# A change to a kernel

A Trainium2 kernel in raw Bass. Each change is traced through the code before it is run; then its result is given, and at the end why.

## The inputs

From the reference program:

~~~python
D_MODEL = 1024
BATCH = 1
SEQ = 256
DEPTH = 2
CHUNK = 64
N_A_LAYERS = DEPTH // 2
N_B_LAYERS = DEPTH - N_A_LAYERS
MIX_WIDTH = D_MODEL
MEM_TOKENS = 256
MEM_HEADS = 4
MEM_WIDTH = D_MODEL // 4
MEM_HEAD_DIM = MEM_WIDTH // MEM_HEADS
A_WIDTH = MIX_WIDTH - MEM_WIDTH
A_HEADS = 4
A_HEAD_DIM = A_WIDTH // A_HEADS
A_CONV = 4
B_HEAD_DIM = 64
B_HEADS = A_WIDTH // B_HEAD_DIM
B_WIDTH = B_HEADS * B_HEAD_DIM
BAND_CHUNKS = 9
BAND = BAND_CHUNKS * CHUNK
KV_PAD = BAND - CHUNK
MAX_REL = 128
REL_SIZE = MAX_REL + CHUNK
D_FF = ((8 * D_MODEL // 3 + 127) // 128) * 128
FFN_CONV = 3
A_IN = 4 * A_WIDTH + 2 * A_HEADS + MEM_WIDTH
B_IN = B_WIDTH + MEM_WIDTH
EPS = 1e-6
D_FF_2 = 2816
N_NORMS = 6
HEAD_DIM = 64
CONV_CH = 512
CONV_K = 31
SWA_HQ = 8
SWA_HKV = 2
SWA_G = SWA_HQ // SWA_HKV
WINDOW = 128
BLK = 128
FOX_H = 16
AB_IN = 2 * CONV_CH + SWA_HQ * HEAD_DIM + 2 * SWA_HKV * HEAD_DIM
AB_OUT = CONV_CH + SWA_HQ * HEAD_DIM
FOX_IN = 3 * FOX_H * HEAD_DIM + FOX_H
NEG = -1e30
def setup_inputs(seed=0):
    out = dict(first_inputs(seed))
    for name, value in second_inputs(seed + 1).items():
        if name != "x":
            out[name + "_2"] = value
    return out
def setup_inputs(seed=0):
    import zlib
    import numpy as np
    out = dict(_drawn_inputs(seed))
    spreads = {}
    factors = {'a_conv_b': 5.126, 'ffn_conv_b': 3.146, 'conv_ln_b_2': 3.628}
    for name, (base, spread) in spreads.items():
        noise = np.random.default_rng([zlib.crc32(name.encode()), seed]).standard_normal(out[name].shape)
        drawn = base * np.exp(spread * noise) if base else spread * noise
        out[name] = __import__('jax').numpy.asarray(drawn.astype(out[name].dtype))
    for name, factor in factors.items():
        out[name] = (out[name] * factor).astype(out[name].dtype)
    return out
~~~

## The kernel

This version passes the check below. Parts that the changes do not touch are left out, as marked.

~~~python
from contextlib import ExitStack
import concourse.bass as bass
from concourse import mybir
F32 = mybir.dt.float32
F32R = mybir.dt.float32r
BF16 = mybir.dt.bfloat16
ALU = mybir.AluOpType
ACT = mybir.ActivationFunctionType
AXX = mybir.AxisListType.X
P = 128
D = 1024
NCH = D // P
SEQ = 256
NTB = SEQ // P
HALF = 512
RING = 10
SLOTE = 1056
# ... lines 18 to 23 left out
A_WIDTH = 768
A_HEADS = 4
A_DH = A_WIDTH // A_HEADS
ACH = A_WIDTH // P
VA = A_DH + 1
DH = 64
B_HEADS = 12
REL = 192
CHUNK = 64
MEM_HEADS = 4
# ... lines 34 to 41 left out
CAUSAL = 3 * P
GATES = 2 * A_HEADS
# ... lines 44 to 53 stand in the diff
    GROUPS[("ffn", f)] = (FFN_AT[f], 4, 512)
def gate_slots(f, s):
    return FFN_AT[f] + 4 + 6 * (s - 1)
def down_slots(f, s):
# ... lines 58 to 74 stand in the diff
POST = 4
FINAL = EV[1]
FREED = {}
def count_releases():
    n = 0
    for name in ORDER:
# ... lines 81 to 85 left out
        if name[0] == "ffn":
            for s in range(1, STEPS):
                for part in range(2):
                    t = gate_slots(name[1], s) + 2 * part
# ... lines 90 to 100 stand in the diff
            [down_slots(name, s) + k for s in range(STEPS) for k in range(2)]
        for t in slots[:-1]:
# ... lines 103 to 112 left out
C_MIX, C_FFN, C_KV, C_FINAL, C_ACW, C_ACB, C_AHG = 0, 16, 32, 40, 48, 96, 108
C_NG2, C_LNG, C_LNB = 128, 224, 228
# ... lines 115 to 123 stand in the diff
    while left:
        n = min(left, P - at % P)
        out.append((at // P, at % P, n))
        at, left = at + n, left - n
    return out
# ... lines 129 to 139 stand in the diff
    return [(0, 256), (256, 512)] if kind.startswith("mem") else [(0, P), (P, CAUSAL)]
def build(nc, x, mem, norm_mix_g, norm_ffn_g, a_w_in, a_gate_b, a_conv_w, a_conv_b, a_head_g, a_w_out,
          kv_norm_g, w_kv, b_w_in, b_rel_bias, b_w_out, mem_w_kv, ffn_w_up, ffn_conv_w, ffn_conv_b,
# ... lines 143 to 146 left out
    with ctx:
# ... lines 148 to 152 left out
        with nc.sbuf_tensor("raw", [P, RING, SLOTE], F32) as raw:
# ... lines 154 to 156 left out
        act_parts = sb("act_parts", [P, 2, NCH, SEQ], F32R)
        with nc.sbuf_tensor("tk", [P, NTB, HALF], F32) as tk:
            pass
        hid_even = sb("hid_even", [P, 2, 2, SEQ], F32R)
        hid_odd = sb("hid_odd", [P, 2, 2, SEQ], F32R)
        rstd = sb("rstd", [P, SEQ])
        with nc.sbuf_tensor("post_g", [P, D], F32) as post_g:
            pass
        mem_out = sb("mem_out", [P, 2, MCH, SEQ], F32R)
        qk = sb("qk", [P, 16, SEQ])
# ... lines 167 to 173 left out
        ident = sb("ident", [P, P])
        mean_c = sb("mean_c", [P, P])
        turn8 = sb("turn8", [P, P])
# ... lines 177 to 196 left out
        rx = sb("rx", [P, NTB])
# ... lines 198 to 200 left out
        with nc.sbuf_tensor("rowf", [FOX_H, 2, CAUSAL], F32R) as rowf:
            pass
        misc = sb("misc", [P, 4 * CAUSAL])
        with nc.sbuf_tensor("aux", [P, B_HEADS * CAUSAL], F32) as aux:
# ... lines 205 to 214 left out
        relb = aux[:, :].rearrange("p (h k) -> p h k", h=B_HEADS)
# ... lines 216 to 226 left out
        qm = qk[:, 14:16, :]
        sqv = tk[:, :, :].rearrange("p b (c t) -> p (b c) t", c=2)
        rstd_c = qk[:, 5, :]
        def diag(j):
            if j < 16:
                return qk[:, 8 + j // 2, j % 2 * P:(j % 2 + 1) * P]
            if j < 30:
                at = (j - 16) // 7 * D + P + (j - 16) % 7 * P
# ... lines 235 to 245 left out
        def act_part(part, c, b):
            return act_parts[:, part, c, b * P:(b + 1) * P]
# ... lines 248 to 251 left out
        rstd2 = rstd[:, :].rearrange("p (a t) -> p a t", a=1).to_broadcast([P, 2, SEQ])
        def hid_whole(s, part):
            return (hid_odd if s % 2 else hid_even)[:, part, :, :]
        def hid_part(s, b, part):
            return hid_whole(s, part)[:, :, b * P:(b + 1) * P]
# ... lines 257 to 263 stand in the diff
            return 4 * NARROW if t in NARROW_SLOTS else 2 * HALF
        two = [ctx.enter_context(nc.psum_tensor(f"two{j}", [P, 1024], F32)) for j in range(4)]
        bank = [two[j // 2][:, j % 2 * 512:(j % 2 + 1) * 512] for j in range(8)]
        acc = [[bank[0], bank[1]], [bank[2], bank[3]]]
# ... lines 268 to 272 left out
        place, before = {}, {}
        for phase, ways in WAYS.items():
# ... lines 275 to 278 left out
        landed = [sem(f"landed{r}") for r in range(RING)]
        hi_done = sem("hi_done")
        lo_done = sem("lo_done")
        w_tm = sem("w_tm")
        w_dn = sem("w_dn")
        pj_full = [sem(f"pj_full{b}") for b in range(NTB)]
        pj_free = [sem(f"pj_free{b}") for b in range(NTB)]
        t_full = [sem(f"t_full{b}") for b in range(NTB)]
        t_free = [sem(f"t_free{b}") for b in range(NTB)]
        acc_full = sem("acc_full")
        xt_full = sem("xt_full")
        ah = sem("ah")
        al = sem("al")
# ... lines 292 to 302 left out
        fp_full = sem("fp_full")
        fp_taken = sem("fp_taken")
        rstd_ps = sem("rstd_ps")
# ... lines 306 to 338 left out
        h_olo = sem("h_olo")
# ... lines 340 to 386 left out
        def cols(c0, c=0, n=1):
            return par[:, c0 + c:c0 + c + n]
        @block.sync
        def _(sp):
            def slot_free(t):
                if t < RING:
                    return
                kind, n = FREED[t - RING]
                sp.wait_ge({"tm": w_tm, "pj": pj_full[1], "gu": gu_full, "fp": fp_full, "dn": w_dn, "acc": acc_full}[kind], n)
            def by_rows(w):
                return w.rearrange("(k p) n -> p k n", p=P)
            def group(name, w, n0):
                a, ns, n = GROUPS[name]
                k, v = NCH // ns, by_rows(w)
                for i in range(ns):
                    slot_free(a + i)
                    sp.dma_start(raw[:, (a + i) % RING, 0:k * n].rearrange("p (k n) -> p k n", k=k),
                                 v[:, i * k:(i + 1) * k, n0:n0 + n]).then_inc(landed[(a + i) % RING], 16)
# ... lines 405 to 448 left out
            def load_relb():
                sp.wait_ge(acc_full, 4 * EV["a"] + 4)
                sp.wait_ge(tab_out, 16)
                sp.dma_start(relb[:, :, 0:P],
                             bass.AP(tensor=tab_dram.tensor, offset=P, ap=[[1, P], [512, B_HEADS], [1, P]])).then_inc(relb_in, 16)
# ... lines 454 to 463 stand in the diff
            for name, n0 in (("ABG", 512), ("ABU", 0), ("ABQ", 1024), ("ABK", 1536)):
                group(name, ab_w_in_2[0], n0)
            out_rows("swa", ab_w_out_2[0])
            def swap_keys():
                for b in range(NTB):
                    sp.wait_ge(t_free[b], TI["ABK"] + 1)
                sp.dma_start(kswap[0:64, :], qk[64:128, 4, :]).then_inc(kswap_in, 16)
                sp.dma_start(kswap[64:128, :], qk[0:64, 4, :]).then_inc(kswap_in, 16)
            swap_keys()
            ffn(3, ffn_w_gate_2[0, 1], 0, ffn_w_up_2[0, 1], 0, ffn_w_down_2[0, 1])
# ... lines 474 to 488 stand in the diff
                for half in range(2):
                    sp.wait_ge(x_upd, 4 * EV[5] + 2 * b + half + 1)
                    sp.dma_start(out[0, b * P:(b + 1) * P, half * HALF:(half + 1) * HALF],
                                 x_tok[:, b, half * HALF:(half + 1) * HALF]).then_inc(stored, 16)
            sp.wait_ge(stored, 16 * 4)
        @block.gpsimd
        def _(pool):
# ... lines 496 to 545 left out
            for h in range(A_HEADS):
                pool.wait_ge(ml_e, h + 1)
                ev = e_sb[:, h % 2, :].rearrange("p (a k) -> p a k", a=3)[:, 0:3:2, :]
                nc.gpsimd.affine_select(out=ev, in_=ev, compare_op=ALU.is_ge, fill=0.0, base=0,
# ... lines 550 to 563 stand in the diff
                    pool.wait_ge(h_max, PAIR0["swa"] + n - 1)
                for half in range(2):
                    slope = 2.0 ** (-8.0 * (2 * n + half + 1) / SWA_HQ)
                    nc.gpsimd.tensor_scalar(swab[:, n % 2, half * CAUSAL:(half + 1) * CAUSAL], dist[:, :],
                                            -slope * DH ** 0.5, None, ALU.mult).then_inc(swab_ready, 1)
# ... lines 569 to 587 left out
        def _(act):
            split = [0]
            def splits(upto):
                while split[0] <= min(upto, SLOTS - 1):
                    t = split[0]
                    act.wait_ge(landed[t % RING], LANDED[t])
                    n = slot_size(t)
                    nc.scalar.copy(w_hi[:, t % RING, 0:n], raw[:, t % RING, 0:n]).then_inc(hi_done, 1)
                    split[0] += 1
# ... lines 597 to 621 left out
            def normed_hi(key, b):
                idx, inst, ni, col = NORMS[key]
                for half in range(2):
                    act.wait_ge(xt_full, 4 * idx + 2 * b + half + 1)
                    for c in range(4 * half, 4 * half + 4):
                        nc.scalar.activation(act_part(0, c, b), acc[b][half][:, c % 4 * P:(c % 4 + 1) * P], ACT.Copy,
                                             scale=cols(col, c)).then_inc(ah, 1)
# ... lines 629 to 646 left out
            def rx_ready(key, b):
                act.wait_ge(rx_done, 2 * NORMS[key][2] + b + 1)
            def whole(name, b):
                act.wait_ge(pj_full[b], GI[name] + 1)
# ... lines 651 to 701 left out
            def to_tk(name, key, b, n=HALF, at=0):
                whole(name, b)
                rx_ready(key, b)
                return nc.scalar.activation(tk[:, b, 0:n], pj[b][:, at:at + n], ACT.Copy, scale=rx[:, b:b + 1])
            def to_values(b, at, lo, n):
                return nc.scalar.activation(vtok[:, b, at:at + n], pj[b][:, lo:lo + n], ACT.Copy, scale=rx[:, b:b + 1])
            def turned(name, dst, b, n):
                act.wait_ge(t_full[b], TI[name] + 1)
                nc.scalar.copy(dst, tb[b][:, 0:n * P].rearrange("p (k t) -> p k t", k=n)).then_inc(t_free[b], 1)
# ... lines 711 to 726 left out
            def pt_copy(phase, n):
                kind, _, _ = PAIRS[phase][n]
                g, w = PAIR0[phase] + n, width(kind)
                act.wait_ge(h_pt, g + 1)
                if g >= 2:
                    act.wait_ge(h_o, g - 1)
                nc.scalar.copy(pt_sb[:, g % 2, :].rearrange("p (a n) -> p a n", a=2)[:, :, 0:w],
                               place[g][:, :].rearrange("p (a n) -> p a n", a=2)[:, :, 0:w]).then_inc(h_ptc, 1)
            def o_hi(phase, n):
                g, (kind, _, c) = PAIR0[phase] + n, PAIRS[phase][n]
                act.wait_ge(h_o, g + 1)
                nc.scalar.copy(out_whole(kind, c, 0), place[g][:, 0:SEQ]).then_inc(h_ohi, 1)
# ... lines 739 to 816 left out
            exps("a_mem", 0)
# ... lines 818 to 824 left out
            exps("a_mem", 1)
# ... lines 826 to 873 left out
            for b in range(NTB):
                for c in range(ACH):
                    if c % 4 == 0:
                        act.wait_ge(ml_t, 2 * b + c // 4 + 1)
                    nc.scalar.activation(act_part(0, c, b), hm_turned(b, c), ACT.Copy, scale=cols(C_AHG, c)).then_inc(ml_yhi, 1)
            splits(45)
# ... lines 880 to 907 stand in the diff
            arrive(EV[1], 2, ACT.Silu)
            ffn(2, False)
# ... lines 910 to 975 left out
                exps("fox", 2 * m)
# ... lines 977 to 979 left out
                exps("fox", 2 * m + 1)
# ... lines 981 to 993 left out
        def _(dve):
            chain = [0]
            split = [0]
            def step(ins):
                chain[0] += 1
                ins.then_inc(dve_step, 1)
                dve.wait_ge(dve_step, chain[0])
            def splits(upto):
                while split[0] <= min(upto, SLOTS - 1):
                    t = split[0]
                    dve.wait_ge(hi_done, t + 1)
                    r, n = t % RING, slot_size(t)
                    nc.vector.tensor_tensor(w_lo[:, r, 0:n], raw[:, r, 0:n], w_hi[:, r, 0:n], ALU.subtract).then_inc(lo_done, 1)
                    split[0] += 1
# ... lines 1008 to 1010 left out
            def rx_ready(key, b):
                dve.wait_ge(rx_done, 2 * NORMS[key][2] + b + 1)
            def normed_lo(key, b):
                idx, inst, ni, col = NORMS[key]
                for half in range(2):
                    dve.wait_ge(ah, 16 * inst + 8 * b + 4 * half + 4)
                    for c in range(4 * half, 4 * half + 4):
                        nc.vector.scalar_tensor_tensor(out=act_part(1, c, b), in0=acc[b][half][:, c % 4 * P:(c % 4 + 1) * P],
                                                       scalar=cols(col, c), in1=act_part(0, c, b), op0=ALU.mult,
                                                       op1=ALU.subtract).then_inc(al, 1)
# ... lines 1021 to 1130 left out
            def turned(name, dst, b, at, n):
                dve.wait_ge(t_full[b], TI[name] + 1)
                return nc.vector.tensor_copy(dst[:, :, b * P:(b + 1) * P],
                                             tb[b][:, at * P:(at + n) * P].rearrange("p (k t) -> p k t", k=n))
# ... lines 1135 to 1181 left out
            def o_lo(phase, n):
                g, (kind, _, c) = PAIR0[phase] + n, PAIRS[phase][n]
                dve.wait_ge(h_ohi, g + 1)
                nc.vector.tensor_tensor(out_whole(kind, c, 1), place[g][:, 0:SEQ], out_whole(kind, c, 0), ALU.subtract).then_inc(h_olo, 1)
# ... lines 1186 to 1348 left out
            for b in range(NTB):
                for c in range(ACH):
                    if c % 4 == 0:
                        dve.wait_ge(ml_yhi, ACH * b + min(c + 4, ACH))
                    nc.vector.scalar_tensor_tensor(out=act_part(1, c, b), in0=hm_turned(b, c), scalar=cols(C_AHG, c),
                                                   in1=act_part(0, c, b), op0=ALU.mult, op1=ALU.subtract).then_inc(ml_ylo, 1)
            splits(45)
# ... lines 1356 to 1378 stand in the diff
            arrive(EV[1], 2)
            ffn(2, False)
            arrive(EV[2], "swa")
            def take_u(b):
                dve.wait_ge(pj_full[b], GI["ABU"] + 1)
# ... lines 1384 to 1387 left out
            def tap(c, j):
                src = apad[:, c, j:j + SEQ]
# ... lines 1390 to 1446 left out
            def f_sums():
                dve.wait_ge(gates_c, 2)
                nc.vector.tensor_scalar(c_sb[:, :, :], st[:, 64:64 + NTB * FOX_H].rearrange("p (b h) -> p b h", b=2), DH ** 0.5,
                                        None, ALU.mult).then_inc(gates_a, 1)
            def f_rows():
                dve.wait_ge(gates_t, 2)
                nc.vector.tensor_copy(pick[:, :], ident[0:FOX_H, 0:FOX_H])
                step(nc.vector.tensor_scalar(rowc[:, :], st[0:FOX_H, SEQ:2 * SEQ], -1.0, None, ALU.mult))
                nc.vector.tensor_copy(rowf[:, 0, 0:P], rowc[:, 0:P])
# ... lines 1456 to 1465 stand in the diff
            take_fvb(0)
            splits(430)
# ... lines 1468 to 1470 left out
            sigmoid_end(2, FOX_H, 0)
            splits(432)
# ... lines 1473 to 1481 stand in the diff
                    o_lo("fox", 2 * m - 2)
                splits(t + 6)
                scores("fox", 2 * m)
                if m:
# ... lines 1486 to 1499 stand in the diff
            arrive(EV["fox"], 5)
            ffn(5, False)
# ... lines 1502 to 1504 left out
        def _(pe):
            def mm(dst, a, w, start, stop):
                return nc.tensor.matmul(dst, a, w, start=start, stop=stop, skip_group_check=True)
            def slot_ready(t):
                pe.wait_ge(lo_done, t + 1)
            def whole_slot(t, k):
                n = slot_size(t) // k
                return [w[:, t % RING, 0:k * n].rearrange("p (k n) -> p k n", k=k) for w in (w_hi, w_lo)]
            def project(name, b):
# ... lines 1514 to 1517 left out
                for k in range(NCH):
# ... lines 1519 to 1521 left out
                    hi, lo = whole_slot(t, per)
# ... lines 1523 to 1549 left out
            def turn(name, b, n, src=None):
                pe.wait_ge(pj_free[b], GI[name] + 1)
                if TI[name]:
                    pe.wait_ge(t_free[b], TI[name])
                src = tk[:, b, :] if src is None else src
                for c in range(n):
                    ins = nc.tensor.transpose(tb[b][:, c * P:(c + 1) * P], src[:, c * P:(c + 1) * P], ident[:, :])
                ins.then_inc(t_full[b], 1)
            def turn_x(key, b):
                idx = NORMS[key][0]
                for half in range(2):
# ... lines 1561 to 1565 left out
                        pe.wait_ge(x_upd, 4 * (idx - 2) + 2 * b + half + 1)
                    for c in range(4):
# ... lines 1568 to 1579 stand in the diff
                def gate_or_up(s, part):
                    n, dst = later(f, s), gate_up(s, part)
                    if s >= 3:
                        pe.wait_ge(ff_hid if part else ff_raw, n - 2)
                    elif s == 2:
                        pe.wait_ge(t_free[part], TI[("ffn", f)] + 1)
                    else:
                        pe.wait_ge(pj_free[part], GI[("ffn", f)] + 1)
                    for i in range(2):
                        t = gate_slots(f, s) + 2 * part + i
                        slot_ready(t)
                        hi, lo = whole_slot(t, 4)
# ... lines 1592 to 1599 left out
                def down(s, b):
# ... lines 1601 to 1606 left out
                    for half in range(2):
                        for k in range(2):
                            t = down_slots(f, s) + k
                            slot_ready(t)
                            hi, lo = whole_slot(t, 2)
# ... lines 1612 to 1616 left out
                            if end:
                                ins.then_inc(acc_full, 1)
                            elif b and half:
                                ins.then_inc(w_dn, 1)
# ... lines 1621 to 1627 stand in the diff
                gate_or_up(1, 1)
                for s in range(1, LAST):
# ... lines 1630 to 1637 left out
            def out_chunk(phase, ready, i, b):
                first, order, _ = OUT[phase]
                c, t = order[i], first + i
# ... lines 1641 to 1647 stand in the diff
                    mm(acc[b][half], a_hi, hi[:, half, :], i == 0, False)
                    mm(acc[b][half], a_hi, lo[:, half, :], False, False)
                    ins = mm(acc[b][half], a_lo, hi[:, half, :], False, end)
                    if end:
                        ins.then_inc(acc_full, 1)
                if b and not end:
                    ins.then_inc(w_dn, 1)
            def project_out(phase, ready, between=None):
# ... lines 1656 to 1682 left out
            def scores(phase, n):
                kind, h0, _ = PAIRS[phase][n]
                g = PAIR0[phase] + n
                if before[g]:
                    pe.wait_ge(h_olo, before[g])
                for half in range(2):
                    h = h0 + half
                    q, k = head_qk(kind, h)
                    dst = place[g][:, half * 512:(half + 1) * 512]
                    if kind == "fox":
# ... lines 1693 to 1704 stand in the diff
                g = PAIR0[phase] + n
                pe.wait_ge(h_p, g + 1)
# ... lines 1707 to 1713 left out
            def values(phase, n):
# ... lines 1715 to 1717 left out
                for half in range(2):
                    dst = place[g][DH * half:DH * (half + 1), :]
                    pt = pt_sb[:, g % 2, half * 512:(half + 1) * 512]
                    nc.tensor.matmul(dst[:, 0:SEQ], head_v(kind, h0 + half, 0), pt[:, 0:SEQ], start=True, stop=False,
                                     skip_group_check=True)
# ... lines 1723 to 1726 left out
            def attention(phase, between=None):
# ... lines 1728 to 1742 left out
            def all_taken(name, last_turn):
                for b in range(NTB):
                    pe.wait_ge(pj_free[b], GI[name] + 1)
                    pe.wait_ge(t_free[b], TI[last_turn] + 1)
# ... lines 1747 to 1860 left out
            def a_ready(c, b):
                if c < ACH:
# ... lines 1863 to 1906 stand in the diff
                    ins = nc.tensor.matmul(bank[i][:, 0:SEQ], diag(j), apad[:, PE_CHUNKS[i], j:j + SEQ], start=j == 0,
                                           stop=j == CONV_K - 1, skip_group_check=True)
# ... lines 1909 to 1951 left out
            def swa_ready(c, b):
                if c < CCH:
                    pe.wait_ge(cv_lo, c + 1)
                else:
                    pe.wait_ge(h_olo, PAIR0["swa"] + c - CCH + 1)
# ... lines 1957 to 1959 left out
            def f_turn():
                pe.wait_ge(gates_a, 2)
# ... lines 1962 to 1991 stand in the diff
            project("FVA", 1)
            fox_part(0, 0, 0)
# ... lines 1994 to 2055 left out
~~~

## The check

Each version is built for the chip and then run in the instruction-level simulator with its race detector on. The run must end, and the outputs must be finite and agree with the reference within bounds. A version can fail by a data race, a semaphore race, a deadlock, NaN or inf, wrong values, a read of memory that it has not written, or a refusal by the build. The simulator fills memory that was never written with NaN and refuses most reads of bytes that still belong to an earlier tile.

## Change 1, to the kernel above

~~~diff
--- before.py
+++ after.py
@@ -44,10 +44,11 @@
 NARROW = 264
 GROUPS = {"M0": (0, 4, 512), "M1": (4, 4, 512), "GQ": (8, 2, NARROW), "VO0": (10, 4, 512), "VO1": (14, 4, 512),
           "QK0": (18, 4, 512), "QK1": (22, 4, 512), "QK2": (26, 4, 512), "VO2": (30, 4, 512),
-          "KV0": (108, 4, 512), "KV1": (112, 4, 512), "KV2": (116, 4, 512), "BIN0": (120, 4, 512), "BIN1": (124, 4, 512),
+          "VA": (108, 4, 512), "VB": (126, 2, 256),
           "ABG": (268, 4, 512), "ABU": (272, 4, 512), "ABQ": (276, 4, 512), "ABK": (280, 2, 256),
           "FV0": (422, 4, 512), "FVB": (426, 2, NARROW), "FVA": (428, 2, NARROW)}
 FOX_PAIRS = 430
+BAND_PARTS = {"QM": 112, "Q0": 114, "Q1": 116, "Q2": 118, "K0": 120, "K1": 122, "K2": 124}
 FFN_AT = [42, 136, 202, 290, 356, 454]
 SLOTS = 520
 for f in range(6):
@@ -58,17 +59,21 @@
     return gate_slots(f, s + 1) + 4 if s < LAST else FFN_AT[f] + 64
 def fox_slots(m, part):
     return FOX_PAIRS + 4 * m + 2 * part
-SPREAD = [0, 1, 2, 3, 4, "fox", 5]
+PARTS = {"VA": list(BAND_PARTS.items()),
+         "FVA": [(("fox", m, part), fox_slots(m, part)) for m in range(4) for part in range(2)]}
+PART_AT = dict(PARTS["VA"] + PARTS["FVA"])
+PI = {name: n for n, name in enumerate(PART_AT)}
+SPREAD = [0, "kv", 1, 2, 3, 4, "fox", 5]
 def later(f, s):
     return LAST * f + s
 NARROW_SLOTS = {a + i for a, ns, n in GROUPS.values() if n == NARROW for i in range(ns)}
 ORDER = ["M0", "M1", "GQ", "VO0", "VO1", "QK0", "QK1", "QK2", "VO2"] + [("ffn", 0)] + \
-        ["KV0", "KV1", "KV2", "BIN0", "BIN1"] + [("ffn", 1)] + [("ffn", 2)] + ["ABG", "ABU", "ABQ", "ABK"] + [("ffn", 3)] + [("ffn", 4)] + \
+        ["VA", "VB"] + [("ffn", 1)] + [("ffn", 2)] + ["ABG", "ABU", "ABQ", "ABK"] + [("ffn", 3)] + [("ffn", 4)] + \
         ["FV0", "FVB", "FVA"] + [("ffn", 5)]
 GI = {name: n for n, name in enumerate(ORDER)}
 TI = {name: n for n, name in enumerate(g for g in ORDER if g not in
-                                       ("VO0", "VO1", "VO2", "KV2", "ABG", "FVB", "FVA", "FV0"))}
-OUT = {"a": (34, [6, 7, 0, 1, 2, 3, 4, 5], 2), "band": (128, [0, 1, 2, 3, 4, 5, 6, 7], 4),
+                                       ("VO0", "VO1", "VO2", "VA", "VB", "ABG", "FVB", "FVA", "FV0"))}
+OUT = {"a": (34, [6, 7, 0, 1, 2, 3, 4, 5], 2), "band": (128, [6, 7, 0, 1, 2, 3, 4, 5], 4),
        "swa": (282, [4, 5, 6, 7, 0, 1, 2, 3], 4), "fox": (446, [0, 1, 2, 3, 4, 5, 6, 7], 4)}
 EVENTS = ["a", 0, "band", 1, 2, "swa", 3, 4, "fox", 5]
 EV = {name: n for n, name in enumerate(EVENTS)}
@@ -90,11 +95,10 @@
                     n += 1
                     FREED[t] = ("tm", n)
                     FREED[t + 1] = ("gu", 2 * later(name[1], s) - 1 + part)
-        if name == "FVA":
-            for i in range(8):
-                n += 1
-                FREED[FOX_PAIRS + 2 * i] = ("tm", n)
-                FREED[FOX_PAIRS + 2 * i + 1] = ("fp", i + 1)
+        for part, t in PARTS.get(name, []):
+            n += 1
+            FREED[t] = ("tm", n)
+            FREED[t + 1] = ("fp", PI[part] + 1)
     n = 0
     for e, name in enumerate(EVENTS):
         slots = [OUT[name][0] + i for i in range(NCH)] if name in OUT else \
@@ -115,9 +119,9 @@
 C_FCW = [256, 384]
 C_FCB = [256 + 66, 384 + 66]
 C_CW, C_CB = 512, 636
-NORMS = {"a": (1, 1, 0, C_MIX), 0: (2, 2, 1, C_FFN), "kv": (3, 3, 2, C_KV), "band": (3, 4, 2, C_MIX + 8),
-         1: (4, 5, 3, C_FFN + 8), 2: (5, 6, 5, C_NG2), "swa": (6, 7, 6, C_NG2 + 16), 3: (7, 8, 7, C_NG2 + 32),
-         4: (8, 9, 8, C_NG2 + 48), "fox": (9, 10, 9, C_NG2 + 64), 5: (10, 11, 10, C_NG2 + 80)}
+NORMS = {"a": (1, 1, 0, C_MIX), 0: (2, 2, 1, C_FFN), "kv": (3, 3, 2, C_KV), "band": (3, 4, 2, C_MIX + 8), "kv2": (3, 5, 2, C_KV),
+         1: (4, 6, 3, C_FFN + 8), 2: (5, 7, 5, C_NG2), "swa": (6, 8, 6, C_NG2 + 16), 3: (7, 9, 7, C_NG2 + 32),
+         4: (8, 10, 8, C_NG2 + 48), "fox": (9, 11, 9, C_NG2 + 64), 5: (10, 12, 10, C_NG2 + 80)}
 N_FINAL = 4
 def a_head_rows(h):
     at, left, out = h * A_DH, A_DH, []
@@ -129,11 +133,11 @@
 def pairs(kind, heads, chunk):
     return [(kind, 2 * j, chunk + j) for j in range(heads // 2)]
 PAIRS = {"a_mem": pairs("mem0", MEM_HEADS, 6),
-         "band": pairs("band", B_HEADS, 0) + pairs("mem1", MEM_HEADS, 6),
+         "band": pairs("mem1", MEM_HEADS, 6) + pairs("band", B_HEADS, 0),
          "swa": pairs("swa", SWA_HQ, 4),
          "fox": pairs("fox", FOX_H, 0)}
 PAIR0 = {"a_mem": 0, "band": 2, "swa": 10, "fox": 14}
-WAYS = {"a_mem": (0, 0), "band": (0, 1, 2, 3) * 2, "swa": (1, 2, 3, 1), "fox": (0, 1, 3, 0, 1, 3, 2, 3)}
+WAYS = {"a_mem": (0, 0), "band": (3, 3, 0, 1, 3, 1, 2, 3), "swa": (1, 2, 3, 1), "fox": (0, 1, 3, 0, 1, 3, 2, 3)}
 def width(kind):
     return 512 if kind.startswith("mem") else CAUSAL
 def cuts(kind):
@@ -257,7 +261,9 @@
         def out_whole(kind, c, part):
             if kind == "fox" and c < 4:
                 return fox_parts[:, part, c, :]
-            if kind == "mem0":
+            if kind == "band" and c < 2:
+                return hid_odd[:, part, c, :]
+            if kind.startswith("mem"):
                 return mem_out[:, part, c - ACH, :]
             return act_parts[:, part, c, :]
         def slot_size(t):
@@ -454,10 +460,19 @@
                 sp.dma_start(relb[:, :, P:CAUSAL],
                              bass.AP(tensor=tab_dram.tensor, offset=0, ap=[[1, P], [512, B_HEADS], [1, 2 * P]])).then_inc(relb_in, 16)
             ffn(0, ffn_w_up[0], DFF, ffn_w_up[0], 0, ffn_w_down[0], {4: load_relb})
+            def part_rows(name, w, n0):
+                for i in range(2):
+                    t = PART_AT[name] + i
+                    slot_free(t)
+                    sp.dma_start(raw[:, t % RING, 0:2 * HALF].rearrange("p (k n) -> p k n", k=4),
+                                 by_rows(w)[:, 4 * i:4 * i + 4, n0:n0 + SEQ]).then_inc(landed[t % RING], 16)
+            group("VA", w_kv, A_WIDTH)
+            part_rows("QM", b_w_in[0], A_WIDTH)
             for j in range(3):
-                group(f"KV{j}", w_kv, j * HALF)
-            for j in range(2):
-                group(f"BIN{j}", b_w_in[0], j * HALF)
+                part_rows(f"Q{j}", b_w_in[0], j * SEQ)
+            for j in range(3):
+                part_rows(f"K{j}", w_kv, j * SEQ)
+            group("VB", w_kv, A_WIDTH + HALF)
             out_rows("band", b_w_out[0])
             ffn(1, ffn_w_up[1], DFF, ffn_w_up[1], 0, ffn_w_down[1])
             ffn(2, ffn_w_gate_2[0, 0], 0, ffn_w_up_2[0, 0], 0, ffn_w_down_2[0, 0])
@@ -474,15 +489,9 @@
             ffn(4, ffn_w_gate_2[1, 0], 0, ffn_w_up_2[1, 0], 0, ffn_w_down_2[1, 0])
             for name, n0 in (("FV0", 2048), ("FVB", 2824), ("FVA", 2560)):
                 group(name, fox_w_in_2[0], n0)
-            fv = by_rows(fox_w_in_2[0])
             for m in range(4):
                 for part in range(2):
-                    for i in range(2):
-                        t = fox_slots(m, part) + i
-                        n0 = part * D + m * SEQ
-                        slot_free(t)
-                        sp.dma_start(raw[:, t % RING, 0:2 * HALF].rearrange("p (k n) -> p k n", k=4),
-                                     fv[:, 4 * i:4 * i + 4, n0:n0 + SEQ]).then_inc(landed[t % RING], 16)
+                    part_rows(("fox", m, part), fox_w_in_2[0], part * D + m * SEQ)
             out_rows("fox", fox_w_out_2[0])
             ffn(5, ffn_w_gate_2[1, 1], 0, ffn_w_up_2[1, 1], 0, ffn_w_down_2[1, 1])
             for b in range(NTB):
@@ -550,14 +559,13 @@
                                         pattern=[[0, 2], [1, P]], channel_multiplier=-1).then_inc(ml_mask, 1)
             def gain_row(vec):
                 pool.dma_start(post_g[:, :], spread(vec, D)).then_inc(gain_in, 16)
-            pool.wait_ge(acc_full, 4 * EV["a"] + 4)
-            gain_row(final_g)
             pool.wait_ge(relb_in, 32)
             for half in (0, 2):
                 v = relb[CHUNK:P, :, half * P + CHUNK:(half + 1) * P]
                 ins = nc.gpsimd.memset(v, NEG)
             ins.then_inc(vec_const, 1)
             pool.wait_ge(acc_full, 4 * EV["band"] + 4)
+            gain_row(final_g)
             nc.gpsimd.memset(apad[:, :, 0:CONV_K - 1], 0.0).then_inc(vec_const, 1)
             def alibi(n):
                 if n >= 2:
@@ -880,28 +888,76 @@
             arrive(EV["a"], 0, ACT.Silu)
             ffn(0, True)
             arrive(EV[0], "kv", None)
-            def take_kv(j, b):
-                name = f"KV{j}"
-                if j == 0:
-                    ins = to_tk(name, "kv", b)
-                elif j == 1:
-                    to_tk(name, "kv", b, SEQ)
-                    ins = to_values(b, 0, SEQ, SEQ)
-                else:
-                    whole(name, b)
-                    ins = to_values(b, SEQ, 0, HALF)
-                ins.then_inc(pj_free[b], 1)
-            for j in range(3):
+            def take_v(name, b, at, n):
+                whole(name, b)
+                rx_ready("kv", b)
+                to_values(b, at, 0, n).then_inc(pj_free[b], 1)
+            def hi_chunk(key, c, b):
+                nc.scalar.activation(act_part(0, c, b), acc[b][c // 4][:, c % 4 * P:(c % 4 + 1) * P], ACT.Copy,
+                                     scale=cols(NORMS[key][3], c)).then_inc(ah, 1)
+            def band_hi(b):
+                if b == 0:
+                    whole("VA", 0)
+                for c in range(NCH):
+                    if b and c % 4 == 0:
+                        act.wait_ge(al, 16 * NORMS["kv"][1] + 8 * b + c + 4)
+                    if b and c % 2 == 0:
+                        act.wait_ge(w_tm, FREED[108 + c // 2][1]) if c < 6 else whole("VA", 1)
+                    hi_chunk("band", c, b)
+            def keys_hi(half):
+                act.wait_ge(fp_full, PI["Q2"] + 1) if half else act.wait_ge(w_tm, FREED[PART_AT["Q2"]][1])
                 for b in range(NTB):
-                    take_kv(j, b)
-                    if j == 2:
-                        normed_hi("band", b)
-                    splits(GROUPS[f"KV{j}"][0] + 9 + 2 * b)
-            for j in range(2):
-                for b in range(NTB):
-                    to_tk(f"BIN{j}", "band", b).then_inc(pj_free[b], 1)
-                    splits(GROUPS[f"BIN{j}"][0] + 9 + 2 * b)
-            attention("band", lambda n: splits(137) if n == 1 else None)
+                    for c in range(4 * half, 4 * half + 4):
+                        hi_chunk("kv2", c, b)
+            take_v("VA", 0, 0, HALF)
+            band_hi(0)
+            splits(115)
+            band_hi(1)
+            take_v("VA", 1, 0, HALF)
+            splits(117)
+            exps("band", 0)
+            splits(119)
+            pt_copy("band", 0)
+            o_hi("band", 0)
+            splits(120)
+            keys_hi(0)
+            splits(121)
+            keys_hi(1)
+            splits(122)
+            exps("band", 1)
+            splits(123)
+            pt_copy("band", 1)
+            splits(124)
+            exps("band", 2)
+            o_hi("band", 1)
+            splits(125)
+            exps("band", 3)
+            splits(126)
+            pt_copy("band", 2)
+            exps("band", 4)
+            splits(127)
+            pt_copy("band", 3)
+            o_hi("band", 2)
+            splits(128)
+            take_v("VB", 0, HALF, SEQ)
+            pt_copy("band", 4)
+            o_hi("band", 3)
+            splits(129)
+            take_v("VB", 1, HALF, SEQ)
+            exps("band", 5)
+            o_hi("band", 4)
+            splits(130)
+            exps("band", 6)
+            pt_copy("band", 5)
+            splits(131)
+            o_hi("band", 5)
+            pt_copy("band", 6)
+            exps("band", 7)
+            splits(133)
+            o_hi("band", 6)
+            pt_copy("band", 7)
+            splits(135)
+            o_hi("band", 7)
             splits(141)
             arrive(EV["band"], 1, ACT.Silu)
             ffn(1, True)
@@ -1356,23 +1412,79 @@
             arrive(EV["a"], 0)
             ffn(0, True)
             arrive(EV[0], "kv")
-            for j in range(2):
-                splits(115 + 4 * j)
+            def lo_chunk(key, c, b):
+                nc.vector.scalar_tensor_tensor(out=act_part(1, c, b), in0=acc[b][c // 4][:, c % 4 * P:(c % 4 + 1) * P],
+                                               scalar=cols(NORMS[key][3], c), in1=act_part(0, c, b), op0=ALU.mult,
+                                               op1=ALU.subtract).then_inc(al, 1)
+            def band_lo(b):
+                for c in range(NCH):
+                    if c % 4 == 0:
+                        dve.wait_ge(ah, 16 * NORMS["band"][1] + 8 * b + c + 4)
+                    lo_chunk("band", c, b)
+            def keys_lo(half):
                 for b in range(NTB):
-                    splits(GROUPS[f"KV{j}"][0] + 9 + 2 * b)
-                    turned(f"KV{j}", qk[:, 6:10, :] if j == 0 else qk[:, 10:12, :], b, 0, 4 - 2 * j).then_inc(t_free[b], 1)
-            normed_lo("band", 0)
+                    dve.wait_ge(ah, 16 * NORMS["kv2"][1] + 8 * half + 4 * b + 4)
+                    for c in range(4 * half, 4 * half + 4):
+                        lo_chunk("kv2", c, b)
+            def take_part(name, src, dst):
+                dve.wait_ge(fp_full, PI[name] + 1)
+                nc.vector.tensor_tensor(dst, src.rearrange("p (k t) -> p k t", k=2), rstd2, ALU.mult).then_inc(fp_taken, 1)
+            band_lo(0)
+            splits(115)
+            band_lo(1)
+            dve.wait_ge(rstd_ps, SPREAD.index("kv") + 1)
+            step(nc.vector.tensor_copy(rstd[:, :], bank[6][:, 0:SEQ]))
+            splits(116)
+            take_part("QM", bank[7], qm)
+            splits(117)
+            scores("band", 0)
+            splits(118)
+            take_part("Q0", bank[4], qk[:, 0:2, :])
+            probs("band", 0)
+            splits(119)
+            take_part("Q1", bank[5], qk[:, 2:4, :])
+            o_lo("band", 0)
+            splits(120)
+            keys_lo(0)
+            scores("band", 1)
+            splits(121)
+            keys_lo(1)
+            take_part("Q2", bank[4], qk[:, 4:6, :])
+            splits(122)
+            probs("band", 1)
+            splits(123)
+            take_part("K0", bank[5], qk[:, 6:8, :])
+            splits(124)
+            scores("band", 2)
+            o_lo("band", 1)
             splits(125)
-            normed_lo("band", 1)
+            take_part("K1", bank[4], qk[:, 8:10, :])
+            scores("band", 3)
+            probs("band", 2)
+            splits(126)
+            scores("band", 4)
+            probs("band", 3)
+            splits(127)
+            take_part("K2", bank[5], qk[:, 10:12, :])
+            o_lo("band", 2)
+            probs("band", 4)
+            splits(128)
+            o_lo("band", 3)
             splits(129)
-            for b in range(NTB):
-                turned("BIN0", qk[:, 0:4, :], b, 0, 4).then_inc(t_free[b], 1)
-                splits(131 + 2 * b)
-            for b in range(NTB):
-                turned("BIN1", qk[:, 4:6, :], b, 0, 2)
-                turned("BIN1", qm, b, 2, 2).then_inc(t_free[b], 1)
+            scores("band", 5)
+            o_lo("band", 4)
+            splits(130)
+            scores("band", 6)
+            probs("band", 5)
+            splits(131)
+            probs("band", 6)
+            o_lo("band", 5)
+            scores("band", 7)
+            splits(133)
+            probs("band", 7)
+            o_lo("band", 6)
             splits(135)
-            attention("band", lambda n: splits(137) if n == 1 else None)
+            o_lo("band", 7)
             splits(141)
             arrive(EV["band"], 1)
             ffn(1, True)
@@ -1456,10 +1568,8 @@
                 step(nc.vector.tensor_copy(rowf[:, 0, P:CAUSAL], rowc[:, :]))
                 nc.vector.tensor_tensor(rowf[:, 1, 0:P], rowc[:, 0:P], rowf[:, 0, 0:P], ALU.subtract)
                 nc.vector.tensor_tensor(rowf[:, 1, P:CAUSAL], rowc[:, :], rowf[:, 0, P:CAUSAL], ALU.subtract).then_inc(gates_m, 1)
-            def take_part(m, part):
-                dve.wait_ge(fp_full, 2 * m + part + 1)
-                nc.vector.tensor_tensor(qk[:, 8 * part + 2 * m:8 * part + 2 * m + 2, :],
-                                        bank[4 + part].rearrange("p (k t) -> p k t", k=2), rstd2, ALU.mult).then_inc(fp_taken, 1)
+            def take_pair(m, part):
+                take_part(("fox", m, part), bank[4 + part], qk[:, 8 * part + 2 * m:8 * part + 2 * m + 2, :])
             dve.wait_ge(rstd_ps, SPREAD.index("fox") + 1)
             step(nc.vector.tensor_copy(rstd[:, :], acc[0][0][:, 0:SEQ]))
             splits(429)
@@ -1473,9 +1583,9 @@
             f_sums()
             splits(433)
             f_rows()
-            take_part(0, 0)
+            take_pair(0, 0)
             splits(435)
-            take_part(0, 1)
+            take_pair(0, 1)
             for m in range(4):
                 t = fox_slots(m, 0)
                 if m:
@@ -1486,14 +1596,14 @@
                     o_lo("fox", 2 * m - 1)
                 splits(t + 7)
                 if m < 3:
-                    take_part(m + 1, 0)
+                    take_pair(m + 1, 0)
                 scores("fox", 2 * m + 1)
                 splits(t + 8)
                 probs("fox", 2 * m)
                 probs("fox", 2 * m + 1)
                 splits(t + 9)
                 if m < 3:
-                    take_part(m + 1, 1)
+                    take_pair(m + 1, 1)
             o_lo("fox", 6)
             o_lo("fox", 7)
             splits(459)
@@ -1568,12 +1678,27 @@
                         ins = nc.tensor.transpose(acc[b][half][:, c * P:(c + 1) * P],
                                                   x_tok[:, b, (4 * half + c) * P:(4 * half + c + 1) * P], ident[:, :])
                     ins.then_inc(xt_full, 1)
-            def spread_rstd(key):
+            def spread_rstd(key, dst):
                 for b in range(NTB):
                     pe.wait_ge(rx_done, 2 * NORMS[key][2] + b + 1)
-                    ins = nc.tensor.matmul(acc[0][0][:, b * P:(b + 1) * P], rx[:, b:b + 1].to_broadcast([P, P]), ident[:, :],
+                    ins = nc.tensor.matmul(dst[:, b * P:(b + 1) * P], rx[:, b:b + 1].to_broadcast([P, P]), ident[:, :],
                                            start=True, stop=True, skip_group_check=True)
                 ins.then_inc(rstd_ps, 1)
+            def part(name, dst, i, normed=None):
+                t = PART_AT[name] + i
+                slot_ready(t)
+                hi, lo = whole_slot(t, 4)
+                for k in range(4):
+                    c = 4 * i + k
+                    if normed:
+                        pe.wait_ge(ah, normed(c))
+                        pe.wait_ge(al, normed(c))
+                    for j in range(2):
+                        d, w = dst[:, j * SEQ:(j + 1) * SEQ], slice(j * P, (j + 1) * P)
+                        mm(d, hi[:, k, w], act_parts[:, 0, c, :], c == 0 and j == 0, False)
+                        mm(d, hi[:, k, w], act_parts[:, 1, c, :], False, False)
+                        ins = mm(d, lo[:, k, w], act_parts[:, 0, c, :], False, c == NCH - 1)
+                ins.then_inc(fp_full if i else w_tm, 1)
             def ffn(f, conv):
                 def turn_hid(b):
                     turn(("ffn", f), b, 4 if conv else 2, gu_t[b] if conv else hid_t[b])
@@ -1621,7 +1746,7 @@
                 turn_x(f, 0)
                 first_project(("ffn", f), 0, f, lambda: turn_x(f, 1))
                 first_project(("ffn", f), 1, f)
-                spread_rstd(f)
+                spread_rstd(f, acc[0][0])
                 turn_hid(0)
                 gate_or_up(1, 0)
                 turn_hid(1)
@@ -1641,7 +1766,7 @@
                 slot_ready(t)
                 ready(c, b)
                 hi, lo = whole_slot(t, 2)
-                kind = "mem0" if phase == "a" and c >= ACH else phase
+                kind = "mem" if phase in ("a", "band") and c >= ACH else phase
                 a_hi, a_lo = (out_whole(kind, c, part)[:, b * P:(b + 1) * P] for part in range(2))
                 end = i == NCH - 1
                 for half in range(2):
@@ -1693,12 +1818,11 @@
                         for part in range(2):
                             nc.tensor.matmul(dst[:, 0:CAUSAL], pick[:, h:h + 1].to_broadcast([FOX_H, P]), rowf[:, part, :],
                                              start=part == 0, stop=False, skip_group_check=True)
+                    if kind == "band":
+                        nc.tensor.matmul(dst[:, 0:CAUSAL], turn8[:, :], relb[:, h, :], start=True, stop=False, skip_group_check=True)
                     for b, (lo, hi) in enumerate(cuts(kind)):
-                        ins = nc.tensor.matmul(dst[:, lo:hi], q[:, b * P:(b + 1) * P], k[:, 0:hi - lo], start=kind != "fox",
-                                               stop=kind != "band", skip_group_check=True)
-                        if kind == "band":
-                            ins = nc.tensor.matmul(dst[:, lo:hi], turn8[:, :], relb[:, h, lo:hi], start=False, stop=True,
-                                                   skip_group_check=True)
+                        ins = nc.tensor.matmul(dst[:, lo:hi], q[:, b * P:(b + 1) * P], k[:, 0:hi - lo],
+                                               start=kind not in ("fox", "band"), stop=True, skip_group_check=True)
                 ins.then_inc(h_s, 1)
             def turns(phase, n):
                 kind, _, _ = PAIRS[phase][n]
@@ -1863,44 +1987,89 @@
                     pe.wait_ge(ml_ylo, ACH * b + c + 1)
             project_out("a", a_ready, {2: turn_heads})
             ffn(0, True)
+            def band_normed(c):
+                return 16 * NORMS["band"][1] + NCH + c + 1
+            def keys_normed(c):
+                return 16 * NORMS["kv2"][1] + 8 * (c // 4) + 4 + c % 4 + 1
+            def band_part(name, dst, i):
+                if i == 0 and name in ("Q2", "K0", "K1", "K2"):
+                    pe.wait_ge(fp_taken, PI[name] - 1)
+                part(name, dst, i, {"QM": band_normed, "K0": keys_normed}.get(name))
+            def band_out(i, b):
+                if i == 0:
+                    pe.wait_ge(h_olo, PAIR0["band"] + (6 if b else 3))
+                out_chunk("band", lambda c, b: pe.wait_ge(h_olo, PAIR0["band"] + (c - 6 if c >= 6 else c + 2) + 1), i, b)
             turn_x("kv", 0)
-            first_project("KV0", 0, "kv", lambda: turn_x("kv", 1))
-            first_project("KV0", 1, "kv")
-            turn("KV0", 0, 4)
-            project("KV1", 0)
-            turn("KV0", 1, 4)
-            project("KV1", 1)
-            turn("KV1", 0, 2)
-            project("KV2", 0)
-            turn("KV1", 1, 2)
-            project("KV2", 1)
-            first_project("BIN0", 0, "band")
-            first_project("BIN0", 1, "band")
-            turn("BIN0", 0, 4)
-            project("BIN1", 0)
-            turn("BIN0", 1, 4)
-            project("BIN1", 1)
-            turn("BIN1", 0, 4)
-            turn("BIN1", 1, 4)
-            all_taken("BIN1", "BIN1")
+            first_project("VA", 0, "kv", lambda: turn_x("kv", 1))
+            first_project("VA", 1, "kv")
+            spread_rstd("kv", bank[6])
+            band_part("QM", bank[7], 0)
+            band_part("QM", bank[7], 1)
+            pe.wait_ge(pj_free[0], GI["VA"] + 1)
+            band_part("Q0", bank[4], 0)
+            pe.wait_ge(fp_taken, PI["QM"] + 1)
+            scores("band", 0)
+            band_part("Q0", bank[4], 1)
+            pe.wait_ge(pj_free[1], GI["VA"] + 1)
+            band_part("Q1", bank[5], 0)
+            turns("band", 0)
+            band_part("Q1", bank[5], 1)
+            values("band", 0)
+            band_part("Q2", bank[4], 0)
+            band_part("Q2", bank[4], 1)
+            scores("band", 1)
+            band_part("K0", bank[5], 0)
+            band_part("K0", bank[5], 1)
+            turns("band", 1)
+            band_part("K1", bank[4], 0)
+            values("band", 1)
             pe.wait_ge(vec_const, 1)
-            def last_of_pairs(phase, n):
-                return lambda: [stage(phase, n + k) for k, stage in ((1, turns), (0, values)) if n + k < len(PAIRS[phase])]
-            def attention_start(phase):
-                last = len(PAIRS[phase])
-                for n in range(last):
-                    scores(phase, n)
-                    if n >= 1:
-                        turns(phase, n - 1)
-                    if n >= 2:
-                        values(phase, n - 2)
+            pe.wait_ge(fp_taken, PI["K0"] + 1)
+            scores("band", 2)
+            band_part("K1", bank[4], 1)
+            scores("band", 3)
+            band_part("K2", bank[5], 0)
+            turns("band", 2)
+            pe.wait_ge(fp_taken, PI["K1"] + 1)
+            scores("band", 4)
+            band_part("K2", bank[5], 1)
+            turns("band", 3)
+            values("band", 2)
+            project("VB", 0)
+            turns("band", 4)
+            values("band", 3)
+            pe.wait_ge(fp_taken, PI["K2"] + 1)
+            project("VB", 1)
+            scores("band", 5)
+            values("band", 4)
+            band_out(0, 0)
+            band_out(1, 0)
+            for b in range(NTB):
+                pe.wait_ge(pj_free[b], GI["VB"] + 1)
+            scores("band", 6)
+            band_out(2, 0)
+            band_out(3, 0)
+            turns("band", 5)
+            band_out(4, 0)
+            values("band", 5)
+            scores("band", 7)
+            turns("band", 6)
+            band_out(0, 1)
+            band_out(1, 1)
+            band_out(2, 1)
+            values("band", 6)
+            turns("band", 7)
+            band_out(3, 1)
+            band_out(5, 0)
+            values("band", 7)
+            band_out(6, 0)
+            band_out(7, 0)
+            for i in range(4, NCH):
+                band_out(i, 1)
+            ffn(1, True)
+            ffn(2, False)
             def pair_ready(phase, first):
                 return lambda c, b: pe.wait_ge(h_olo, PAIR0[phase] + c - first + 1)
-            attention_start("band")
-            pe.wait_ge(h_olo, PAIR0["band"] + 6)
-            project_out("band", pair_ready("band", 0), {1: last_of_pairs("band", 6), 3: last_of_pairs("band", 7)})
-            ffn(1, True)
-            ffn(2, False)
             def conv_taps(i, lo, hi):
                 for j in range(lo, hi):
                     pe.wait_ge(diags, CONV_K * i + j + 1)
@@ -1962,30 +2131,22 @@
                 for b in range(NTB):
                     ins = nc.tensor.transpose(st[0:FOX_H, SEQ + b * P:SEQ + (b + 1) * P], c_sb[:, b, :], ident[:, :])
                 ins.then_inc(gates_t, 1)
-            def fox_part(m, part, i):
-                dst, t = bank[4 + part], fox_slots(m, part) + i
+            def fox_part(m, which, i):
+                name = ("fox", m, which)
                 if i == 0 and m:
-                    pe.wait_ge(fp_taken, 2 * m + part - 1)
+                    pe.wait_ge(fp_taken, PI[name] - 1)
                 if i == 0 and m == 0:
-                    pe.wait_ge(pj_free[part], GI["FVA"] + 1)
-                slot_ready(t)
-                hi, lo = whole_slot(t, 4)
-                for k in range(4):
-                    for j in range(2):
-                        c, d, w = 4 * i + k, dst[:, j * SEQ:(j + 1) * SEQ], slice(j * P, (j + 1) * P)
-                        mm(d, hi[:, k, w], act_parts[:, 0, c, :], c == 0 and j == 0, False)
-                        mm(d, hi[:, k, w], act_parts[:, 1, c, :], False, False)
-                        ins = mm(d, lo[:, k, w], act_parts[:, 0, c, :], False, c == NCH - 1)
-                ins.then_inc(fp_full if i else w_tm, 1)
+                    pe.wait_ge(pj_free[which], GI["FVA"] + 1)
+                part(name, bank[4 + which], i)
             def fox_scores(n):
-                pe.wait_ge(fp_taken, 2 * (n // 2) + 2)
+                pe.wait_ge(fp_taken, PI[("fox", n // 2, 1)] + 1)
                 scores("fox", n)
             def fox_out(i, b):
                 out_chunk("fox", pair_ready("fox", 0), i, b)
             turn_x("fox", 0)
             first_project("FV0", 0, "fox", lambda: turn_x("fox", 1))
             first_project("FV0", 1, "fox")
-            spread_rstd("fox")
+            spread_rstd("fox", acc[0][0])
             project("FVB", 0)
             project("FVB", 1)
             project("FVA", 0)
~~~

### Trace

1. Hunks in order.
 - Constants: KV0–2/BIN0–1 become VA (108, 4 slots), parts QM..K2 (112–125) and VB (126, 2 slots). PARTS, PI, FREED, SPREAD, ORDER and TI are altered.
 - OUT["band"] order becomes [6,7,0..5] from slot 128. NORMS gains "kv2" as inst 5. The memory pairs come first, and WAYS["band"] is (3,3,0,1,3,1,2,3).
 - out_whole: band chunks 0–1 go to hid_odd, mem to mem_out.
 - SP: part_rows loads. Pool: gain_row moves after the band's acc_full.
 - ACT and DVE: the band phase is written as explicit lists with `splits`. take_part is shared with fox.
 - PE: spread_rstd gets a destination, part is shared, relb is multiplied first, and the band is an explicit list.

2. Do the part indices agree with the bank reuse? PI runs QM 0, Q0 1, Q1 2, Q2 3, K0 4, K1 5, K2 6, then fox 7..14. Q2 into bank 4 waits fp_taken ≥ 2 (Q0 taken). K0 into bank 5 waits 3 (Q1). K1 waits 4 (Q2) and K2 waits 5 (K0). Fox m=1 part 0 has PI 9 and waits 8, so part 7 is taken. DVE takes in the same order.

3. Can ACT overwrite act_parts under PE's VA reads? band_hi(0) follows `whole("VA", 0)`. band_hi(1) waits FREED[108 + c//2], which is slots 108–110 for chunks 0–5, then `whole("VA", 1)`. Each VA slot holds 2 chunks, so each wait covers the chunks it frees. DVE's low parts follow `ah`, so they inherit these waits.

4. Counts for ah/al. kv ends at 64, band at 80, kv2 at 96. band_normed(7) = 64+8+7+1 = 80. keys_normed(3) = 80+4+3+1 = 88 and keys_normed(7) = 96, matching the order half, b, c. keys_hi(0) waits w_tm of slot 118 (Q2 chunks 0–3 read), and keys_hi(1) waits fp_full of Q2.

5. Could ACT and DVE read one PSUM bank together, which the Trainium skill's PSUM page counts as a collision? band_hi(1) waits al 60 on bank 2 and al 64 on bank 3, so DVE has left each. band_lo waits ah per four chunks, so ACT is already on the next bank. keys_hi goes banks 0, 2, 1, 3, with keys_lo a bank behind it. Q2 follows QM, which needed al 80, so band_lo has finished before the keys begin.

6. Pair banks. Pair 0 (banks 6, 7) waits `fp_taken, PI["QM"] + 1`, and DVE copied rstd out of bank 6 before that take. Pair 2 (banks 0, 1) follows K0, whose last wait is al 96. Pair 4's banks 6, 7 were last used by pair 1, which `before` guards. Pair 6 (banks 4, 5) waits both pj_free of VB. band_out b=0 waits h_olo for pairs 0–2, and b=1 for pairs 0–5, so acc[1] is free of pairs 3 and 5.

7. Outputs. Pairs 2 and 3 land in hid_odd while VB still reads act_parts. o_hi 4 writes act_parts chunk 2 only after `take_v("VB", 1, ...)` on ACT, which waits for PE's VB. post_g and the later mem_out are allocated over the same freed span, so the moved gain_row matters; it now waits the band's last acc_full, after the mem_out reads.

8. relb first with start=True over 384 columns, then the q·k matmuls with start=False: the first sets the bits and the second adds. vec_const ≥ 1 covers the masked relb before pair 2.

9. Ring loading. Slot 128 waits FREED[118] and slot 132 waits FREED[122]. All come from parts PE has already executed, so landing is not the limit. Splitting is: PE's `slot_ready(t)` needs lo_done ≥ t+1, DVE's split of t needs hi_done ≥ t+1, and ACT's split is placed by hand.

10. Early split placement. Slot 117 (Q1, second half) follows turns 0 on PE; ACT has splits(117) before exps 0, DVE before scores 0. Slot 124 precedes turns 2; ACT splits(124) precedes exps 2, DVE splits(124) precedes scores 2. Slot 125 follows scores 4; ACT splits(125) precedes exps 3. VB's 126 and 127 follow values 2; ACT splits(127) needs only turns up to 2 before it. No cycle here.

11. Slots 128–130. band_out(0,0) and (1,0) follow values 4. ACT's splits(129) needs values 3 and VB 0, both earlier on PE. DVE's splits(129) needs values up to 3. Slot 130 for band_out(2,0): ACT's splits(130) follows o_hi 4 (values 4, earlier), and DVE's follows o_lo 4. They proceed.

12. Slot 131: is it split before PE needs it? PE runs `scores("band", 6)`, `band_out(2, 0)`, `band_out(3, 0)`, `turns("band", 5)`. In out_chunk `t = first + i` = 128 + 3 = 131, so PE waits lo_done ≥ 132. DVE reaches t = 131 only in splits(131), which waits hi_done ≥ 132. ACT runs splits(130), `exps("band", 6)`, `pt_copy("band", 5)`, `splits(131)`. `splits` is inclusive, so splits(130) stops with t = 130 done and hi_done = 131.

13. What does pt_copy 5 wait for? `act.wait_ge(h_pt, g + 1)` with g = 2 + 5 = 7 needs h_pt ≥ 8, the signal of turns 5. Turns 5 stands behind band_out(3,0) in PE's program. So PE waits for lo_done 132, DVE for hi_done 132, ACT for h_pt 8, and h_pt 8 needs PE. That is a cycle.

14. Could another path split 131? pt_copy, o_hi and o_lo are printed whole and contain no split. The bodies of exps, scores and probs are left out; the printed callers put `splits` between stages. Nothing printed breaks the cycle.

15. The next slot has the same shape. band_out(4,0) needs slot 132 before values 5. ACT's splits(133) follows o_hi 5, which waits h_o for values 5, and DVE's splits(133) follows o_lo 5. Both engines would be stuck there even if 131 were cleared.

16. Weighing. Reuse of banks, act_parts, hid_odd and mem_out is closed by named waits. The split placement around band_out(3,0) is a cycle independent of timing, with a second at band_out(4,0). The expected first failure is a hang in the band attention, PE at slot 131. The remaining doubt is a split hidden in the left-out stage bodies.

Verdict before the run: it deadlocks (chance of passing: 7 in 100).

### Result

The version deadlocked.

~~~text
DeadlockException: Deadlock detected!
simulate(): machine quiescent with 12 timeline(s) still parked — deadlock:
  Core 0: DVE waits for ACT, ACT waits for PE, PE waits for DVE.
  Core 0: DVE is stuck at I-4655 (TensorTensor, kernel.py:1062): hi_done (Sem110) is 131 and must be >= 132. ACT I-2068 (TensorCopy, kernel.py:603) would add 1, but comes 2 instructions after I-2065, where ACT is stuck; 388 more instructions would add to it.
  Core 0: ACT is stuck at I-2065 (EventSemaphore, just before kernel.py:741): h_pt (Sem176) is 7 and must be >= 8. PE I-9924 (Matmult, kernel.py:1835) would add 1, but comes 12 instructions after I-9911, where PE is stuck; 14 more instructions would add to it.
  Core 0: PE is stuck at I-9911 (EventSemaphore, just before kernel.py:1617): lo_done (Sem111) is 131 and must be >= 132. DVE I-4655 (TensorTensor, kernel.py:1062) would add 1, but DVE is stuck at it; 388 mo
~~~

## Trying a fix

Steps 12 and 13 found it: PE lacks lo_done 132 (131) in band_out(3, 0), DVE lacks hi_done 132 (131), and ACT lacks h_pt 8 (7) in pt_copy 5. Step 15 gives the twin at slot 132. Both slots must be split before pt_copy 5 and o_lo 5.

~~~diff
--- before.py
+++ after.py
@@ -949,6 +949,6 @@
             splits(130)
             exps("band", 6)
+            splits(132)
             pt_copy("band", 5)
-            splits(131)
             o_hi("band", 5)
             pt_copy("band", 6)
@@ -1477,5 +1477,5 @@
             scores("band", 6)
             probs("band", 5)
-            splits(131)
+            splits(132)
             probs("band", 6)
             o_lo("band", 5)
~~~

ACT splits 131 and 132 after exps 6, which needs only scores 6, and DVE follows after probs 5. Their ring slots were freed by Q-and-K parts 121 and 122, long executed, so landing adds no cycle. Slot 133 follows exps 7 and slots 134 and 135 precede o_hi 7 and o_lo 7, all in time. The risk is a race or wrong value in the tail that the hang hid. Chance of passing: 85 in 100.

The patched version passed the check.

The run confirms that the patched order ends with right values in the simulator; it was not run on a chip. The patch cures the fault and keeps the change. "Both slots must be split before pt_copy 5" is too strong: on ACT, slot 132 need only precede `o_hi("band", 5)`, so `pt_copy("band", 5)` waits behind one extra split. "needs only scores 6" guesses at the left-out `exps`. No hunk was tested alone.

## Why change 1 failed

Each engine executes its own list of waits in program order, so a split that PE awaits may not stand behind a wait on a later PE stage. That rule comes from the code. Before the change, both engines had split all eight slots of the output projection before `attention("band", ...)` (ACT's last `splits(GROUPS[f"BIN{j}"][0] + 9 + 2 * b)` reaches 135, and DVE has `splits(135)`), and `project_out` began only after `attention_start`. The second cycle, at `band_out(4, 0)`, follows from the same rule, but no run shows it by itself.

A chip would hang too (not run), since the Trainium skill's page on debugging hangs names an unsatisfiable set of semaphore waits as a usual cause.

The trace in hindsight. The verdict before the run was right. Steps 12 and 13 decided it.

Step 10 is false in "needs only turns up to 2": before `splits(127)` ACT also runs `o_hi("band", 1)`, which waits h_o for values 1, and `exps("band", 4)`, whose left-out body presumably waits for scores 4, a stage that PE runs after turns 2. Both stages stand earlier on PE than `project("VB", 0)`, so no cycle follows.

Step 6's "which `before` guards" rests on left-out lines that fill `before`. Step 14's doubt about a hidden split is settled by the deadlock. Step 15's second cycle recounts correctly; the patched version lacks it, through `splits(132)` on both engines.

To carry over. When weight splits are hand-placed among attention stages on several engines, check for each slot that every engine's split precedes, in its own program, any wait, direct or through another engine, on a PE stage that PE issues after its use of that slot.
